# A change to a kernel

A Trainium2 kernel in Tile for eight cores. Each change is traced through the code before it is run; then its result is given, and at the end why.

## The inputs

From the reference program:

~~~python
D_MODEL = 1024
BATCH = 1
SEQ = 512
DEPTH = 2
CHUNK = 64
N_EVEN = (DEPTH + 1) // 2
N_ODD = DEPTH // 2
D_MIX = D_MODEL
D_A = D_MIX // 2
A_HEADS = 8
A_HEAD_DIM = D_A // A_HEADS
A_CONV = 4
LRU_C = 8.0
D_B = D_MIX // 2
B_GROUPS = 8
B_GROUP_DIM = D_B // B_GROUPS
SGU_BLOCK = 128
N_HEADS = 16
HEAD_DIM = D_MODEL // N_HEADS
N_PREV_CHUNKS = 8
BAND = (N_PREV_CHUNKS + 1) * CHUNK
MAX_REL = 256
N_REL = 2 * MAX_REL + 1
D_FF = 2752
FFN_CONV = 3
EPS = 1e-6
NEG_INF = -1e30
kernel_name = "hybrid_rglru_sgu_bandattn_convffn"
~~~

The reference program's inputs, by name, type and shape, before any split over the cores:

~~~text
x: bfloat16 [1, 512, 1024]
norm_ab: bfloat16 [1, 1024]
w_in_ab: bfloat16 [1, 1024, 2048]
lru_conv_w: bfloat16 [1, 4, 512]
lru_conv_b: bfloat16 [1, 512]
lru_gate_r_w: bfloat16 [1, 8, 64, 64]
lru_gate_r_b: bfloat16 [1, 512]
lru_gate_i_w: bfloat16 [1, 8, 64, 64]
lru_gate_i_b: bfloat16 [1, 512]
lru_lambda: bfloat16 [1, 512]
sgu_ln_g: bfloat16 [1, 512]
sgu_ln_b: bfloat16 [1, 512]
sgu_w: bfloat16 [1, 8, 128, 128]
sgu_b: bfloat16 [1, 8, 128]
w_out_ab: bfloat16 [1, 1024, 1024]
norm_attn: bfloat16 [1, 1024]
w_qkv: bfloat16 [1, 1024, 3072]
rel_bias: bfloat16 [1, 16, 513]
w_o: bfloat16 [1, 1024, 1024]
norm_ffn: bfloat16 [2, 1024]
ffn_w_up: bfloat16 [2, 1024, 5504]
ffn_conv_w: bfloat16 [2, 3, 5504]
ffn_conv_b: bfloat16 [2, 5504]
ffn_w_down: bfloat16 [2, 2752, 1024]
norm_final: bfloat16 [1024]
~~~

## The kernel

This version passes the check below. Parts that the changes do not touch are left out, as marked.

~~~python
from concourse import mybir
import concourse.bass as bass
from concourse.masks import make_identity
ALL8 = ("core_a", "core_b", "hbm")
GROUPS = [list(range(8))]
PIECES = [(0, 256), (256, 512)]
T = 512
KT = 8
FF = 344
FFT = [128, 128, 88]
PAD = 4
LRU_C = 8.0
EPS = 1e-6
BF = mybir.dt.bfloat16
F16 = mybir.dt.float16
F32 = mybir.dt.float32
F32R = mybir.dt.float32r
I32 = mybir.dt.int32
AF = mybir.ActivationFunctionType
ALU = mybir.AluOpType
AX = mybir.AxisListType
def input_shard_spec():
# ... lines 23 to 42 left out
class K:
    def __init__(self, tc, ins, outs):
        self.tc = tc
        self.nc = tc.nc
        self.ins = {k: v[:] for k, v in ins.items()}
        self.out = outs[0]
    def rstd(self, out, ms):
        self.nc.gpsimd.tensor_tensor(out, ms, self.powc[:, 0:1].broadcast_to(list(ms.shape)), ALU.pow)
    def row_bcast(self, rb, j, rstd):
        nc = self.nc
        s, e = PIECES[j]
        n = e - s
        nt = n // 128
        dg = self.work.tile([128, nt, 128], F32R, tag="dg", name="dg")
        psb = self.ps.tile([128, n], F32, tag="misc", bufs=3, name="psb")
        for t in range(nt):
            nc.vector.tensor_scalar(dg[:, t, :], self.ident[:], rstd[:, t : t + 1], None, ALU.mult)
            nc.tensor.matmul(
                psb[:, t * 128 : (t + 1) * 128], lhsT=self.ones_r[:], rhs=dg[:, t, :], start=True, stop=True
            )
        nc.scalar.copy(rb[:, PAD + s : PAD + e], psb[:])
    def load(self):
        nc, ins = self.nc, self.ins
        W = self.wpool
        dma = nc.sync.dma_start
        x = ins["x"][0]
        self.xin = W.tile([128, 4, 1024], BF, name="xin")
        self.w_in = W.tile([128, KT, 256], BF, name="w_in")
        self.w_in16 = W.tile([128, KT, 256], F16, name="w_in16")
        self.w_out = W.tile([128, KT, 128], BF, name="w_out")
        self.w_o = W.tile([128, KT, 128], BF, name="w_o")
        self.w_qkv = W.tile([128, KT, 3, 128], BF, name="w_qkv")
        self.w_up = [W.tile([128, KT, 2, FF], BF, name=f"w_up{l}") for l in range(2)]
        self.w_dn = [W.tile([128, 3, KT, 128], BF, name=f"w_dn{l}") for l in range(2)]
        self.xs = W.tile([128, 4, 128], BF, name="xs")
        self.prA = W.tile([16, 128], BF, name="prA")
        self.prB = W.tile([52, 128], BF, name="prB")
        self.gates = W.tile([65, 2, 64], BF, name="gates")
        self.sguw = W.tile([128, 128], BF, name="sguw")
        self.bsrow = W.tile([1, 128], BF, name="bsrow")
        self.lnb_b = W.tile([128, 64], BF, name="lnb_b")
        self.relraw = W.tile([2, 513], BF, name="relraw")
        self.reltab = W.tile([2, 640], BF, name="reltab")
        self.relr = W.tile([128, 2, 512], BF, name="relr")
        self.relw = W.tile([128, 2, 512], BF, name="relw")
        prA, prB = self.prA, self.prB
        for t in range(4):
            nc.scalar.dma_start(out=self.xin[:, t, :], in_=x[t * 128 : (t + 1) * 128, :])
        nc.vector.memset(prA[:], 0.0)
        nc.vector.memset(prB[:], 0.0)
        pid = nc.sync.partition_id()
        wi = ins["w_in_ab"][0]
        for g, src in enumerate((0, 2, 1, 3)):
            dma(
                out=self.w_in[:, :, g * 64 : (g + 1) * 64],
                in_=wi[:, bass.ds(pid * 64 + 512 * src, 64)].rearrange("(t p) c -> p t c", p=128),
            )
        g = nc.gpsimd.dma_start
        g(out=prA[0:8, :], in_=ins["norm_ab"][0].rearrange("(k p) -> k p", p=128))
        g(out=prA[8:12, 0:64], in_=ins["lru_conv_w"][0])
        g(out=prA[12:13, 0:64], in_=ins["lru_conv_b"])
        g(out=prA[13:14, 0:64], in_=ins["lru_lambda"])
        g(out=prA[14:15, 64:128], in_=ins["sgu_ln_g"])
        g(out=self.gates[0:64, 0, :], in_=ins["lru_gate_r_w"][0, 0])
        g(out=self.gates[0:64, 1, :], in_=ins["lru_gate_i_w"][0, 0])
        g(out=self.gates[64:65, 0, :], in_=ins["lru_gate_r_b"])
        g(out=self.gates[64:65, 1, :], in_=ins["lru_gate_i_b"])
        g(out=self.sguw[:], in_=ins["sgu_w"][0, 0])
        g(out=self.bsrow[:], in_=ins["sgu_b"][0])
        g(out=self.lnb_b[:], in_=ins["sgu_ln_b"].broadcast_to([128, 64]))
        dma(
            out=self.xs[:],
            in_=x[:, bass.ds(pid * 128, 128)].rearrange("(t p) c -> p t c", p=128),
        )
        dma(out=prB[48:49, :], in_=ins["norm_attn"])
        dma(out=prB[49:51, :], in_=ins["norm_ffn"])
        dma(out=prB[51:52, :], in_=ins["norm_final"].unsqueeze(0))
        wo = ins["w_out_ab"][0]
        dma(out=self.w_out[0:64, :, :], in_=wo[0:512, :].rearrange("(r p) c -> p r c", p=64))
        dma(out=self.w_out[64:128, :, :], in_=wo[512:1024, :].rearrange("(r p) c -> p r c", p=64))
        cw = ins["ffn_conv_w"].rearrange("l k (g c) -> (l k g) c", g=2)
        cb = ins["ffn_conv_b"].rearrange("l (g c) -> (l g) c", g=2)
        for t in range(3):
            off = pid * FF + t * 128
            dma(out=prB[t * 12 : t * 12 + 12, 0 : FFT[t]], in_=cw[:, bass.ds(off, FFT[t])])
            dma(out=prB[36 + t * 4 : 40 + t * 4, 0 : FFT[t]], in_=cb[:, bass.ds(off, FFT[t])])
        def ffn_up(l):
            for t in range(2):
                o = 2752 * t
                dma(
                    out=self.w_up[l][:, :, t, :],
                    in_=ins["ffn_w_up"][l, :, bass.ds(pid * FF + o, FF)].rearrange("(t p) c -> p t c", p=128),
                )
        def ffn_dn(l):
            wd = ins["ffn_w_down"][l].rearrange("(r q) c -> q r c", q=FF)
            for t in range(3):
                dma(
                    out=self.w_dn[l][0 : FFT[t], t, :, :],
                    in_=wd[t * 128 : t * 128 + FFT[t], :, :],
                )
        ffn_up(0)
        dma(out=self.relraw[:], in_=ins["rel_bias"][0])
# ... lines 145 to 154 left out
        scr = nc.dram_tensor("rel_scratch", [2, 640], BF)
        dma(out=scr[:, 0:639], in_=self.reltab[:, 0:639])
        for h in range(2):
            dma(out=self.relr[:, h, :], in_=bass.AP(scr, h * 640, [[1, 128], [1, 512]]))
        dma(out=self.w_o[:], in_=ins["w_o"][0].rearrange("(r p) c -> p r c", p=128))
        ffn_up(1)
        ffn_dn(1)
    def prep(self):
        nc = self.nc
        W = self.wpool
        self.ident = W.tile([128, 128], BF, name="ident")
        make_identity(nc, self.ident[:])
        self.ident16 = W.tile([128, 128], F16, name="ident16")
        nc.gpsimd.tensor_copy(self.ident16[:], self.ident[:])
        self.powc = W.tile([128, 2], F32, name="powc")
        nc.gpsimd.memset(self.powc[:, 0:1], -0.5)
        nc.gpsimd.memset(self.powc[:, 1:2], 0.5)
        self.ones = W.tile([128, 128], BF, name="ones")
        nc.gpsimd.memset(self.ones[:], 1.0)
        self.mean1 = W.tile([128, 1], BF, name="mean1")
        nc.gpsimd.memset(self.mean1[:], 1.0 / 1024)
        self.ones_r = W.tile([128, 128], F32R, name="ones_r")
        nc.gpsimd.memset(self.ones_r[:].bitcast(F32), 1.0)
        self.xT = W.tile([128, KT, PAD + T], BF, name="xT")
        nc.gpsimd.memset(self.xT[:, :, 0:PAD], 0.0)
        self.rb = [W.tile([128, PAD + T], F32, name=f"rb{i}") for i in range(2)]
        for b in self.rb:
            nc.gpsimd.memset(b[:, 0:PAD], 0.0)
        self.ac = W.tile([65, T], F16, name="ac")
        nc.gpsimd.memset(self.ac[64:65, :], 1.0)
        for st in range(2):
            nc.gpsimd.memset(self.x_recv[st][0][:, :, 0:1], 0.0)
    def prep2(self):
        nc = self.nc
        W = self.wpool
        pst = self.ps.tile([128, 16], BF, tag="misc", bufs=3, name="pst")
        nc.tensor.transpose(pst[:], self.prA[:], self.ident[0:16, 0:16])
        self.pa = W.tile([128, 16], F32, name="pa")
        nc.vector.tensor_copy(self.pa[:], pst[:])
        pa = self.pa
        for k in range(KT):
            nc.vector.tensor_scalar(self.w_in16[:, k, :], self.w_in[:, k, :], pa[:, k : k + 1], None, ALU.mult)
        nc.scalar.preload_act_table_set("natural_log_exp_and_others")
        sp = W.tile([64, 8], F32, name="sp")
        lam = pa[0:64, 13:14]
        nc.vector.tensor_scalar(sp[:, 0:1], lam, -1.0, None, ALU.mult)
        nc.vector.tensor_tensor(sp[:, 3:4], lam, sp[:, 0:1], ALU.min)
        nc.vector.tensor_scalar(sp[:, 4:5], sp[:, 0:1], 0.0, None, ALU.max)
        nc.scalar.activation(sp[:, 1:2], sp[:, 3:4], AF.Exp)
        nc.scalar.activation(sp[:, 2:3], sp[:, 1:2], AF.Ln, bias=1.0)
        nc.vector.tensor_tensor(sp[:, 6:7], sp[:, 4:5], sp[:, 2:3], ALU.add)
        nc.vector.tensor_scalar(sp[:, 5:6], sp[:, 6:7], 0.5 * LRU_C * 0.5, None, ALU.mult)
        nc.scalar.preload_act_table_set("gelu_apprx_tanh_and_others")
        self.sp = sp
        psw = self.ps.tile([128, 128], BF, tag="misc", bufs=3, name="psw")
        nc.tensor.transpose(psw[:], self.sguw[:], self.ident[:])
        self.swT = W.tile([128, 128], BF, name="swT")
        nc.vector.tensor_copy(self.swT[:], psw[:])
        nc.vector.memset(self.swT[64:128, 0:64], 0.0)
        psc = self.ps.tile([128, 128], F32, tag="misc", bufs=3, name="psc")
        nc.tensor.matmul(psc[64:128, :], lhsT=self.lnb_b[:], rhs=self.swT[:], start=True, stop=False)
        nc.tensor.matmul(
            psc[64:128, :], lhsT=self.ones[0:1, 0:64], rhs=self.bsrow[:], start=False, stop=True
        )
        self.sguC = W.tile([128, 128], F32, name="sguC")
        nc.vector.tensor_copy(self.sguC[64:128, :], psc[64:128, :])
    def prep_res(self):
        nc = self.nc
        self.xres = self.wpool.tile([128, T], F32, name="xres")
        psx = self.ps.tile([128, T], BF, tag="misc", bufs=3, name="psx")
        for t in range(4):
            nc.tensor.transpose(psx[:, t * 128 : (t + 1) * 128], self.xs[:, t, :], self.ident[:])
        nc.vector.tensor_copy(self.xres[:], psx[:])
        pst = self.ps.tile([128, 52], BF, tag="misc", bufs=3, name="pstb")
        nc.tensor.transpose(pst[:], self.prB[:], self.ident[0:52, 0:52])
        self.pc = self.wpool.tile([128, 52], F32, name="pc")
        nc.vector.tensor_copy(self.pc[:], pst[:])
        nc.vector.tensor_scalar(self.pc[:, 1:48:2], self.pc[:, 1:48:2], 0.5, None, ALU.mult)
    def prep_bias(self):
        nc = self.nc
        flip = self.wpool.tile([128, 128], BF, name="flip")
# ... lines 236 to 240 left out
        for h in range(2):
            psf = self.ps.tile([128, 512], F32, tag="misc", bufs=3, name="psf")
            nc.tensor.matmul(psf[:], lhsT=flip[:], rhs=self.relr[:, h, :], start=True, stop=True)
            nc.vector.tensor_copy(self.relw[:, h, :], psf[:])
        nc.vector.memset(self.relw[0:64, :, 448:512], -1e30)
    def first_norm(self, j):
        nc = self.nc
        s, e = PIECES[j]
        t0, t1 = s // 128, e // 128
        nt = t1 - t0
        n = e - s
        ss = self.small.tile([128, nt], F32, tag="fn_ss", name="ss")
        rstd = self.small.tile([128, nt], F32, tag="fn_r", name="rstd")
        for t in range(t0, t1):
            junk = self.work.tile([128, 1024], BF, tag="junk", bufs=1, name="junk")
            nc.scalar.activation(
                junk[:], self.xin[:, t, :], AF.Square, scale=1.0 / 32, accum_out=ss[:, t - t0 : t - t0 + 1]
            )
        nc.vector.tensor_scalar(ss[:], ss[:], EPS, None, ALU.add)
        self.rstd(rstd[:], ss[:])
        self.row_bcast(self.rb[1], j, rstd)
        kpb = 1024 // n
        for k0 in range(0, KT, kpb):
            pst = self.ps.tile([128, kpb, n], BF, tag="misc", bufs=3, name="pstx")
            for k in range(kpb):
                for t in range(nt):
                    nc.tensor.transpose(
                        pst[:, k, t * 128 : (t + 1) * 128],
                        self.xin[:, t0 + t, (k0 + k) * 128 : (k0 + k + 1) * 128],
                        self.ident[:],
                    )
            dst = self.xT[:, k0 : k0 + kpb, PAD + s : PAD + e]
            if (k0 // kpb) % 2 == 0:
                nc.scalar.copy(dst, pst[:])
            else:
                nc.vector.tensor_copy(dst, pst[:])
        return rstd
    def mixer_in(self, j, rstd):
        nc = self.nc
        s, e = PIECES[j]
        n = e - s
        nt = n // 128
        xT, rb = self.xT, self.rb[1]
        st = {}
        psv = self.ps.tile([128, nt, 64], F32, tag="acc", bufs=2, name="psv")
        for t in range(nt):
            for k in range(KT):
                nc.tensor.matmul(
                    psv[:, t, :],
                    lhsT=xT[:, k, PAD + s + t * 128 : PAD + s + (t + 1) * 128],
                    rhs=self.w_in16[:, k, 192:256],
                    start=k == 0,
                    stop=k == KT - 1,
                )
        psz = self.ps.tile([128, n + 3], F32, tag="up", bufs=3, name="psz")
        for k in range(KT):
            nc.tensor.matmul(
                psz[:], lhsT=self.w_in16[:, k, 0:128], rhs=xT[:, k, PAD + s - 3 : PAD + e],
                start=k == 0, stop=k == KT - 1,
            )
        psg = self.ps.tile([128, n], F32, tag="up", bufs=3, name="psg")
        for k in range(KT):
            nc.tensor.matmul(
                psg[0:64, :], lhsT=self.w_in16[:, k, 128:192], rhs=xT[:, k, PAD + s : PAD + e],
                start=k == 0, stop=k == KT - 1,
            )
        W = self.work
        gv = W.tile([128, nt, 64], F32, tag="gv", name="gv")
        for t in range(nt):
            nc.scalar.activation(gv[:, t, :], psv[:, t, :], AF.Gelu_apprx_tanh, scale=rstd[:, t : t + 1])
        lnst = self.keep.tile([128, nt, 6], F32, name=f"lnst{j}")
        for t in range(nt):
            nc.vector.bn_stats(lnst[:, t, :], gv[:, t, :])
        cc = self.cc
        recv = self.ln_recv[j]
        sem = self.sem()
        cc.remote_dma_broadcast_einops(
            recv[:], lnst[:].rearrange("p t f -> p (t f)"), remote_sem=sem, repeat="R p f -> S p R f"
        )
        cc.wait_inc(sem, 16, acquire=[recv[:]])
        pa = self.pa
        z = W.tile([128, n + 3], F32, tag="mz", name="mz")
        nc.vector.tensor_tensor(z[:], psz[:], rb[:, PAD + s - 3 : PAD + e], ALU.mult)
        zg = W.tile([64, n], F32, tag="mzg", name="mzg")
        nc.vector.tensor_tensor(zg[:], psg[0:64, :], rb[0:64, PAD + s : PAD + e], ALU.mult)
        c = W.tile([64, n], F32, tag="cva", bufs=1, name="cva")
        nc.scalar.activation(c[:], z[0:64, 3 : 3 + n], AF.Identity, bias=pa[0:64, 12:13], scale=pa[0:64, 11:12])
        c2 = W.tile([64, n], F32, tag="cvb", bufs=1, name="cvb")
        nc.vector.scalar_tensor_tensor(c2[:], z[0:64, 2 : 2 + n], pa[0:64, 10:11], c[:], ALU.mult, ALU.add)
        c3 = W.tile([64, n], F32, tag="cvc", bufs=1, name="cvc")
        nc.vector.scalar_tensor_tensor(c3[:], z[0:64, 1 : 1 + n], pa[0:64, 9:10], c2[:], ALU.mult, ALU.add)
        ac = self.ac
        nc.vector.scalar_tensor_tensor(ac[0:64, s:e], z[0:64, 0:n], pa[0:64, 8:9], c3[:], ALU.mult, ALU.add)
        psr = self.ps.tile([64, 2, n], F32, tag="misc", bufs=3, name="psr")
        for g in range(2):
            nc.tensor.matmul(psr[:, g, :], lhsT=self.gates[:, g, :], rhs=ac[:, s:e], start=True, stop=True)
        ga = W.tile([64, n], F32, tag="ga", name="ga")
        gu = W.tile([128, n], F32, tag="gu", name="gu")
        nc.scalar.activation(ga[:], zg[:], AF.Gelu_apprx_tanh)
        nc.scalar.activation(gu[64:128, :], z[64:128, 3 : 3 + n], AF.Gelu_apprx_tanh)
        th = W.tile([64, 2, n], F32, tag="th", name="th")
        nc.scalar.activation(th[:], psr[:], AF.Tanh, scale=0.5)
        tt = W.tile([64, n], F32, tag="tt", name="tt")
        nc.scalar.activation(tt[:], th[:, 0, :], AF.Tanh, bias=self.sp[:, 5:6], scale=self.sp[:, 5:6])
        st.update(ga=ga, gu=gu, th=th, tt=tt, gv=gv, recv=recv)
        self.mx[j] = st
    def mixer_sgu(self, j):
        nc = self.nc
        s, e = PIECES[j]
        n = e - s
        nt = n // 128
        W = self.work
        st = self.mx[j]
        mv = self.small.tile([128, nt, 2], F32, tag="mv", name="mv")
        rv = st["recv"][:].rearrange("p r (t f) -> p r t f", f=6)
        for t in range(nt):
            nc.vector.bn_aggr(mv[:, t, :], rv[:, :, t, :])
        rstd = self.small.tile([128, nt], F32, tag="lnr", name="lnr")
        nc.vector.tensor_scalar(rstd[:], mv[:, :, 1], EPS, None, ALU.add)
        self.rstd(rstd[:], rstd[:])
        vn = W.tile([128, nt, 64], F16, tag="vn", name="vn")
        for t in range(nt):
            nc.vector.tensor_scalar(
                vn[:, t, :], st["gv"][:, t, :], mv[:, t, 0:1], rstd[:, t : t + 1], ALU.subtract, ALU.mult
            )
        psm = self.ps.tile([128, n], F32, tag="misc", bufs=3, name="psm")
        for t in range(nt):
            nc.tensor.matmul(
                psm[64:128, t * 128 : (t + 1) * 128], lhsT=vn[:, t, :], rhs=self.swT[:], start=True, stop=True
            )
        y = self.ypay[j]
        m = W.tile([128, n], F32, tag="sgm", name="sgm")
        nc.vector.scalar_tensor_tensor(
            m[64:128, :].rearrange("p (t i) -> p t i", i=128),
            psm[64:128, :].rearrange("p (t i) -> p t i", i=128),
            self.pa[64:128, 14:15],
            self.sguC[64:128, :].unsqueeze(1).broadcast_to([64, nt, 128]),
            ALU.mult,
            ALU.add,
        )
        nc.vector.tensor_tensor(y[64:128, :], m[64:128, :], st["gu"][64:128, :], ALU.mult)
    def mixer_lru(self, j):
        nc = self.nc
        s, e = PIECES[j]
        n = e - s
        W = self.work
        st = self.mx[j]
        th, tt = st["th"], st["tt"]
        sq = W.tile([64, n], F32, tag="lsq", bufs=1, name="lsq")
        nc.vector.tensor_scalar(tt[:], tt[:], 0.0, None, ALU.max)
        nc.gpsimd.tensor_tensor(sq[:], tt[:], self.powc[0:64, 1:2].broadcast_to([64, n]), ALU.pow)
        den = W.tile([64, n], F32, tag="lden", bufs=1, name="lden")
        nc.vector.tensor_scalar(den[:], tt[:], 1.0, None, ALU.add)
        rc = W.tile([64, n], F32, tag="lrc", bufs=1, name="lrc")
        nc.vector.reciprocal(rc[:], den[:])
        a = W.tile([64, n], F32, tag="la", name="la")
        nc.vector.tensor_scalar(a[:], rc[:], 2.0, -1.0, ALU.mult, ALU.add)
        ix = W.tile([64, n], F32, tag="lix", bufs=1, name="lix")
        nc.vector.scalar_tensor_tensor(ix[:], th[:, 1, :], 1.0, self.ac[0:64, s:e], ALU.add, ALU.mult)
        ir = W.tile([64, n], F32, tag="lir", bufs=1, name="lir")
        nc.vector.tensor_tensor(ir[:], ix[:], rc[:], ALU.mult)
        u = W.tile([64, n], F32, tag="lu", bufs=1, name="lu")
        nc.vector.tensor_tensor(u[:], ir[:], sq[:], ALU.mult)
        h = self.hs
        init = 0.0 if s == 0 else h[:, s - 1 : s]
        nc.vector.tensor_tensor_scan(h[:, s:e], a[:], u[:], init, ALU.mult, ALU.add)
        y = self.ypay[j]
        nc.vector.tensor_tensor(y[0:64, :], h[:, s:e], st["ga"][:], ALU.mult)
        self.bcast(self.y_recv[j][:], y)
    def sem(self):
        self.nsem += 1
        return self.cc.sems[self.nsem - 1]
    def bcast(self, recv, src):
        sem = self.sem()
        self.cc.remote_dma_broadcast_einops(
            recv, src[:], remote_sem=sem, repeat="R p f -> S p R f"
        )
        self.cc.wait_inc(sem, 16, acquire=[recv])
    def proj_out(self, j, recv, w, stage, gcol):
        nc = self.nc
        s, e = PIECES[j]
        n = e - s
        ps = self.ps.tile([128, n], F32, tag="acc", bufs=2, name="pso")
        for r in range(8):
            nc.tensor.matmul(ps[:], lhsT=w[:, r, :], rhs=recv[:, r, :], start=r == 0, stop=r == 7)
        self.resid(j, ps, stage, gcol)
    def resid(self, j, ps, stage, gcol):
# ... lines 428 to 430 left out
        nt = n // 128
# ... lines 432 to 434 left out
        sq = self.work.tile([128, n], BF, tag="sq", name="sq")
        nc.scalar.activation(sq[:], xr, AF.Square)
        pay = self.xpay[stage][j]
        pss = self.ps.tile([128, nt], F32, tag="misc", bufs=3, name="pss")
# ... lines 439 to 445 left out
        else:
            xg = self.work.tile([128, n], BF, tag="xgf", name="xgf")
            nc.vector.tensor_scalar(xg[:], xr, g, None, ALU.mult)
            pst = self.ps.tile([128, n], BF, tag="misc", bufs=3, name="pstf")
# ... lines 450 to 456 left out
    def norm_stats(self, j, stage):
# ... lines 458 to 460 left out
        nt = n // 128
        recv = self.x_recv[stage][j]
        ss = self.small.tile([128, nt], F32, tag="nss", name="nss")
# ... lines 464 to 466 left out
        rstd = self.small.tile([128, nt], F32, tag="nrs", name="nrs")
        self.rstd(rstd[:], ss[:])
        return rstd
    def norm_in(self, j, stage):
        nc = self.nc
        s, e = PIECES[j]
        recv = self.x_recv[stage][j]
        if j > 0 and stage != 1:
            m = (PIECES[j - 1][1] - PIECES[j - 1][0]) // 2
            nc.vector.tensor_copy(recv[:, :, 0:1], self.x_recv[stage][j - 1][:, :, m : m + 1])
        rstd = self.norm_stats(j, stage)
        self.row_bcast(self.rb[stage % 2], j, rstd)
        return rstd
    def ffn_up(self, j, l, stage):
# ... lines 481 to 483 left out
        rb = self.rb[stage % 2]
        recv = self.x_recv[stage][j]
        W = self.work
        for t in range(3):
            m = FFT[t]
            res = []
            for g in range(2):
                ps = self.ps.tile([128, n + 2], F32, tag="up", bufs=3, name="psup")
                for k in range(KT):
                    nc.tensor.matmul(
                        ps[0:m, :],
                        lhsT=self.w_up[l][:, k, g, t * 128 : t * 128 + m],
                        rhs=recv[:, k, 0 : 1 + n // 2].bitcast(BF),
                        start=k == 0,
                        stop=k == KT - 1,
                    )
                def col(i):
                    c = t * 12 + (3 * l + i) * 2 + g if i < 3 else 36 + t * 4 + 2 * l + g
                    return self.pc[0:m, c : c + 1]
                z = W.tile([128, n + 2], F32, tag="fz", name="fz")
                nc.vector.tensor_tensor(z[0:m, :], ps[0:m, :], rb[0:m, PAD + s - 2 : PAD + e], ALU.mult)
                a = W.tile([128, n], F32, tag="fa", name="fa")
                nc.scalar.activation(
                    a[0:m, :], z[0:m, 2 : 2 + n], AF.Identity, bias=col(3), scale=col(2)
                )
                b = W.tile([128, n], F32, tag="fb", name="fb")
                nc.vector.scalar_tensor_tensor(
                    b[0:m, :], z[0:m, 1 : 1 + n], col(1), a[0:m, :], ALU.mult, ALU.add
                )
                c = W.tile([128, n], F32 if g == 0 else F16, tag=f"fc{g}", name="fc")
                nc.vector.scalar_tensor_tensor(
                    c[0:m, :], z[0:m, 0:n], col(0), b[0:m, :], ALU.mult, ALU.add
                )
                res.append(c)
            gt, ut = res
            th = W.tile([128, n], F32, tag="fth", name="fth")
            nc.scalar.activation(th[0:m, :], gt[0:m, :], AF.Tanh, scale=0.5)
            sg = W.tile([128, n], F16, tag="fsg", name="fsg")
            nc.vector.scalar_tensor_tensor(sg[0:m, :], th[0:m, :], 1.0, gt[0:m, :], ALU.add, ALU.mult)
            h = self.hpay[l][j][t]
            nc.vector.tensor_tensor(h[:], sg[0:m, :], ut[0:m, :], ALU.mult)
            self.bcast(self.h_recv[l][j][t][:], h)
    def ffn_down(self, j, l, stage, gcol):
# ... lines 527 to 529 left out
        ps = self.ps.tile([128, n], F32, tag="acc", bufs=2, name="psd")
# ... lines 531 to 539 left out
    def qkv(self, j, stage, rstd):
# ... lines 541 to 543 left out
        rb = self.rb[stage % 2][:, PAD + s : PAD + e]
        xg = self.x_recv[stage][j]
        for i, dst in enumerate((self.qT, self.kT)):
            ps = self.ps.tile([128, n], F32, tag="acc", bufs=2, name="psqk")
# ... lines 548 to 556 left out
        for t in range(s // 128, e // 128):
            ps = self.ps.tile([128, 128], F32, tag="acc", bufs=2, name="psv2")
# ... lines 559 to 565 left out
    def attn(self, j):
        nc = self.nc
        s, e = PIECES[j]
        W = self.work
        o = self.opay[j]
        for qt in range(s // 128, e // 128):
            w = (qt + 1) * 128
            pso = self.ps.tile([128, 128], F32, tag="acc", bufs=2, name="psov")
            for h in range(2):
                hp = slice(h * 64, (h + 1) * 64)
                pss = self.ps.tile([128, w], F32, tag="up", bufs=3, name="pssc")
# ... lines 577 to 580 left out
                sb = W.tile([128, 512], F32, tag="asb", name="asb")
                mx = self.small.tile([128, 4], F32, tag="amx", name="amx")
# ... lines 583 to 587 left out
                p = W.tile([128, 512], F16, tag="ap", name="ap")
# ... lines 589 to 591 left out
                pst = self.ps.tile([128, 512], F16, tag="misc", bufs=3, name="pstp")
# ... lines 593 to 596 left out
                pt = W.tile([128, 512], F16, tag="apt", name="apt")
# ... lines 598 to 608 left out
    def final(self, j):
# ... lines 610 to 612 left out
        nt = n // 128
        recv = self.x_recv[3][j]
        rstd = self.norm_stats(j, 3)
        for t in range(nt):
            fo = self.work.tile([128, 8, 128], BF, tag="asb", name="fo")
# ... lines 618 to 623 left out
    def build(self):
        tc, nc = self.tc, self.nc
        NP = len(PIECES)
        self.nsem = 0
        self.mx = [None] * NP
# ... lines 629 to 634 left out
        ):
            kp = self.keep
            ln = [e - s for s, e in PIECES]
            self.ln_recv = [kp.tile([128, 8, ln[j] // 128 * 6], F32, name=f"lnr{j}") for j in range(NP)]
            self.ypay = [kp.tile([128, ln[j]], F16, name=f"yp{j}") for j in range(NP)]
            self.y_recv = [kp.tile([128, 8, ln[j]], F16, name=f"yr{j}") for j in range(NP)]
            xw = [n // 2 + n // 128 for n in ln]
            self.xpay = [[kp.tile([128, xw[j]], F32, name=f"xp{st}_{j}") for j in range(NP)] for st in range(4)]
            xr = [[kp.tile([128, 8, 1 + xw[j]], F32, name=f"xr{st}_{j}") for j in range(NP)] for st in range(2)]
            self.x_recv = [xr[0], xr[1], xr[0], xr[1]]
            self.hpay = [[[kp.tile([FFT[t], ln[j]], F16, name=f"hp{l}_{j}_{t}") for t in range(3)] for j in range(NP)] for l in range(2)]
            hr = [[kp.tile([FFT[t], 8, ln[j]], F16, name=f"hr{j}_{t}") for t in range(3)] for j in range(NP)]
            self.h_recv = [hr, hr]
            self.opay = [kp.tile([128, ln[j]], F16, name=f"op{j}") for j in range(NP)]
            self.o_recv = self.y_recv
            self.qT = kp.tile([128, T], F16, name="qT")
            self.kT = kp.tile([128, T], F16, name="kT")
            self.vt = kp.tile([128, 4, 128], F16, name="vt")
            self.hs = kp.tile([64, T], F32, name="hs")
            shared = [*self.ln_recv, *self.y_recv]
            shared = [t[:] for t in shared]
            for st in range(2):
                shared += [t[:, :, 1:] for t in self.x_recv[st]]
            for j in range(NP):
                shared += [t[:] for t in hr[j]]
            nsem = (1 + 1 + 4 + 6 + 1) * NP
            with tc.collective(replica_groups=GROUPS, shared_outs=shared, sems=nsem) as self.cc:
                P = range(NP)
                self.prep()
                self.load()
                self.prep2()
                for j in P:
                    rstd = self.first_norm(j)
                    self.mixer_in(j, rstd)
                    self.mixer_sgu(j)
                    self.mixer_lru(j)
                self.prep_res()
                for j in P:
                    self.proj_out(j, self.y_recv[j], self.w_out, 0, 49)
                for j in P:
                    self.norm_in(j, 0)
# ... lines 676 to 690 left out
                for j in P:
                    self.final(j)
def kernel(tc, ins, outs):
    K(tc, ins, outs).build()
~~~

## The check

Each version is built for the chip and then run in the instruction-level simulator with its race detector on. The run must end, and the outputs must be finite and agree with the reference within bounds. A version can fail by a data race, a semaphore race, a deadlock, NaN or inf, wrong values, a read of memory that it has not written, or a refusal by the build. The simulator fills memory that was never written with NaN and refuses most reads of bytes that still belong to an earlier tile. Tile gives a tile its slot at its first write; tiles of one tag take their slots in the order in which the code first writes them, while other ready work may be reordered; a deadlock over slots is found when the kernel is built.

## Change 1, to the kernel above

~~~diff
--- before.py
+++ after.py
@@ -75,7 +75,8 @@
         self.w_up = [W.tile([128, KT, 2, FF], BF, name=f"w_up{l}") for l in range(2)]
         self.w_dn = [W.tile([128, 3, KT, 128], BF, name=f"w_dn{l}") for l in range(2)]
         self.xs = W.tile([128, 4, 128], BF, name="xs")
-        self.prA = W.tile([16, 128], BF, name="prA")
+        self.prA = W.tile([8, 128], BF, name="prA")
+        self.prN = W.tile([8, 128], BF, name="prN")
         self.prB = W.tile([52, 128], BF, name="prB")
         self.gates = W.tile([65, 2, 64], BF, name="gates")
         self.sguw = W.tile([128, 128], BF, name="sguw")
@@ -86,10 +87,12 @@
         self.relr = W.tile([128, 2, 512], BF, name="relr")
         self.relw = W.tile([128, 2, 512], BF, name="relw")
         prA, prB = self.prA, self.prB
-        for t in range(4):
-            nc.scalar.dma_start(out=self.xin[:, t, :], in_=x[t * 128 : (t + 1) * 128, :])
+        adma = nc.scalar.dma_start
         nc.vector.memset(prA[:], 0.0)
         nc.vector.memset(prB[:], 0.0)
+        for t in range(4):
+            adma(out=self.xin[:, t, :], in_=x[t * 128 : (t + 1) * 128, :])
+        dma(out=self.prN[:], in_=ins["norm_ab"][0].rearrange("(k p) -> k p", p=128))
         pid = nc.sync.partition_id()
         wi = ins["w_in_ab"][0]
         for g, src in enumerate((0, 2, 1, 3)):
@@ -97,12 +100,11 @@
                 out=self.w_in[:, :, g * 64 : (g + 1) * 64],
                 in_=wi[:, bass.ds(pid * 64 + 512 * src, 64)].rearrange("(t p) c -> p t c", p=128),
             )
+        adma(out=prA[0:4, 0:64], in_=ins["lru_conv_w"][0])
+        adma(out=prA[4:5, 0:64], in_=ins["lru_conv_b"])
+        adma(out=prA[5:6, 0:64], in_=ins["lru_lambda"])
+        adma(out=prA[6:7, 64:128], in_=ins["sgu_ln_g"])
         g = nc.gpsimd.dma_start
-        g(out=prA[0:8, :], in_=ins["norm_ab"][0].rearrange("(k p) -> k p", p=128))
-        g(out=prA[8:12, 0:64], in_=ins["lru_conv_w"][0])
-        g(out=prA[12:13, 0:64], in_=ins["lru_conv_b"])
-        g(out=prA[13:14, 0:64], in_=ins["lru_lambda"])
-        g(out=prA[14:15, 64:128], in_=ins["sgu_ln_g"])
         g(out=self.gates[0:64, 0, :], in_=ins["lru_gate_r_w"][0, 0])
         g(out=self.gates[0:64, 1, :], in_=ins["lru_gate_i_w"][0, 0])
         g(out=self.gates[64:65, 0, :], in_=ins["lru_gate_r_b"])
@@ -166,9 +168,10 @@
         make_identity(nc, self.ident[:])
         self.ident16 = W.tile([128, 128], F16, name="ident16")
         nc.gpsimd.tensor_copy(self.ident16[:], self.ident[:])
-        self.powc = W.tile([128, 2], F32, name="powc")
+        self.powc = W.tile([128, 1], F32, name="powc")
         nc.gpsimd.memset(self.powc[:, 0:1], -0.5)
-        nc.gpsimd.memset(self.powc[:, 1:2], 0.5)
+        self.tiny = W.tile([64, 1], F32, name="tiny")
+        nc.gpsimd.memset(self.tiny[:], 1e-30)
         self.ones = W.tile([128, 128], BF, name="ones")
         nc.gpsimd.memset(self.ones[:], 1.0)
         self.mean1 = W.tile([128, 1], BF, name="mean1")
@@ -187,24 +190,34 @@
     def prep2(self):
         nc = self.nc
         W = self.wpool
-        pst = self.ps.tile([128, 16], BF, tag="misc", bufs=3, name="pst")
-        nc.tensor.transpose(pst[:], self.prA[:], self.ident[0:16, 0:16])
-        self.pa = W.tile([128, 16], F32, name="pa")
+        pst = self.ps.tile([128, 8], BF, tag="misc", bufs=3, name="pstn")
+        nc.tensor.transpose(pst[:], self.prN[:], self.ident[0:8, 0:8])
+        self.pn = W.tile([128, 8], F32, name="pn")
+        nc.vector.tensor_copy(self.pn[:], pst[:])
+        for k in range(KT):
+            nc.vector.tensor_scalar(
+                self.w_in16[:, k, :], self.w_in[:, k, :], self.pn[:, k : k + 1], None, ALU.mult
+            )
+    def prep3(self):
+        nc = self.nc
+        W = self.wpool
+        pst = self.ps.tile([128, 8], BF, tag="misc", bufs=3, name="pst")
+        nc.tensor.transpose(pst[:], self.prA[:], self.ident[0:8, 0:8])
+        self.pa = W.tile([128, 8], F32, name="pa")
         nc.vector.tensor_copy(self.pa[:], pst[:])
         pa = self.pa
-        for k in range(KT):
-            nc.vector.tensor_scalar(self.w_in16[:, k, :], self.w_in[:, k, :], pa[:, k : k + 1], None, ALU.mult)
-        nc.scalar.preload_act_table_set("natural_log_exp_and_others")
         sp = W.tile([64, 8], F32, name="sp")
-        lam = pa[0:64, 13:14]
+        lam = pa[0:64, 5:6]
         nc.vector.tensor_scalar(sp[:, 0:1], lam, -1.0, None, ALU.mult)
         nc.vector.tensor_tensor(sp[:, 3:4], lam, sp[:, 0:1], ALU.min)
         nc.vector.tensor_scalar(sp[:, 4:5], sp[:, 0:1], 0.0, None, ALU.max)
+        nc.scalar.preload_act_table_set("natural_log_exp_and_others")
         nc.scalar.activation(sp[:, 1:2], sp[:, 3:4], AF.Exp)
         nc.scalar.activation(sp[:, 2:3], sp[:, 1:2], AF.Ln, bias=1.0)
+        nc.scalar.preload_act_table_set("gelu_apprx_tanh_and_others")
         nc.vector.tensor_tensor(sp[:, 6:7], sp[:, 4:5], sp[:, 2:3], ALU.add)
-        nc.vector.tensor_scalar(sp[:, 5:6], sp[:, 6:7], 0.5 * LRU_C * 0.5, None, ALU.mult)
-        nc.scalar.preload_act_table_set("gelu_apprx_tanh_and_others")
+        nc.vector.tensor_scalar(sp[:, 5:6], sp[:, 6:7], 0.25 * LRU_C, None, ALU.mult)
+        nc.vector.tensor_scalar(sp[:, 7:8], sp[:, 6:7], -0.5 * LRU_C, None, ALU.mult)
         self.sp = sp
         psw = self.ps.tile([128, 128], BF, tag="misc", bufs=3, name="psw")
         nc.tensor.transpose(psw[:], self.sguw[:], self.ident[:])
@@ -243,22 +256,30 @@
             nc.tensor.matmul(psf[:], lhsT=flip[:], rhs=self.relr[:, h, :], start=True, stop=True)
             nc.vector.tensor_copy(self.relw[:, h, :], psf[:])
         nc.vector.memset(self.relw[0:64, :, 448:512], -1e30)
-    def first_norm(self, j):
+    def first_stats(self, j):
         nc = self.nc
         s, e = PIECES[j]
         t0, t1 = s // 128, e // 128
         nt = t1 - t0
-        n = e - s
         ss = self.small.tile([128, nt], F32, tag="fn_ss", name="ss")
         rstd = self.small.tile([128, nt], F32, tag="fn_r", name="rstd")
         for t in range(t0, t1):
-            junk = self.work.tile([128, 1024], BF, tag="junk", bufs=1, name="junk")
-            nc.scalar.activation(
-                junk[:], self.xin[:, t, :], AF.Square, scale=1.0 / 32, accum_out=ss[:, t - t0 : t - t0 + 1]
-            )
+            acc = ss[:, t - t0 : t - t0 + 1]
+            junk = self.work.tile([128, 1024], BF, tag=f"junk{t % 2}", bufs=1, name="junk")
+            if t % 2 == 0:
+                nc.scalar.activation(junk[:], self.xin[:, t, :], AF.Square, scale=1.0 / 32, accum_out=acc)
+            else:
+                nc.vector.tensor_tensor_reduce(
+                    junk[:], self.xin[:, t, :], self.xin[:, t, :], 1.0 / 1024, 0.0, ALU.mult, ALU.add, acc
+                )
         nc.vector.tensor_scalar(ss[:], ss[:], EPS, None, ALU.add)
         self.rstd(rstd[:], ss[:])
-        self.row_bcast(self.rb[1], j, rstd)
+        return rstd
+    def first_T(self, j):
+        nc = self.nc
+        s, e = PIECES[j]
+        n = e - s
+        t0, nt = s // 128, n // 128
         kpb = 1024 // n
         for k0 in range(0, KT, kpb):
             pst = self.ps.tile([128, kpb, n], BF, tag="misc", bufs=3, name="pstx")
@@ -274,13 +295,12 @@
                 nc.scalar.copy(dst, pst[:])
             else:
                 nc.vector.tensor_copy(dst, pst[:])
-        return rstd
-    def mixer_in(self, j, rstd):
+    def mixer_mm(self, j):
         nc = self.nc
         s, e = PIECES[j]
         n = e - s
         nt = n // 128
-        xT, rb = self.xT, self.rb[1]
+        xT = self.xT
         st = {}
         psv = self.ps.tile([128, nt, 64], F32, tag="acc", bufs=2, name="psv")
         for t in range(nt):
@@ -304,109 +324,118 @@
                 psg[0:64, :], lhsT=self.w_in16[:, k, 128:192], rhs=xT[:, k, PAD + s : PAD + e],
                 start=k == 0, stop=k == KT - 1,
             )
+        self.mx[j] = dict(psv=psv, psz=psz, psg=psg)
+    def mixer_v(self, j, rstd):
+        nc = self.nc
+        s, e = PIECES[j]
+        n = e - s
+        nt = n // 128
+        st = self.mx[j]
         W = self.work
         gv = W.tile([128, nt, 64], F32, tag="gv", name="gv")
         for t in range(nt):
-            nc.scalar.activation(gv[:, t, :], psv[:, t, :], AF.Gelu_apprx_tanh, scale=rstd[:, t : t + 1])
+            nc.scalar.activation(gv[:, t, :], st["psv"][:, t, :], AF.Gelu_apprx_tanh, scale=rstd[:, t : t + 1])
         lnst = self.keep.tile([128, nt, 6], F32, name=f"lnst{j}")
         for t in range(nt):
             nc.vector.bn_stats(lnst[:, t, :], gv[:, t, :])
-        cc = self.cc
-        recv = self.ln_recv[j]
-        sem = self.sem()
-        cc.remote_dma_broadcast_einops(
-            recv[:], lnst[:].rearrange("p t f -> p (t f)"), remote_sem=sem, repeat="R p f -> S p R f"
-        )
-        cc.wait_inc(sem, 16, acquire=[recv[:]])
-        pa = self.pa
+        self.bcast(self.ln_recv[j][:], lnst[:].rearrange("p t f -> p (t f)"))
+        st["gv"] = gv
+    def mixer_conv(self, j):
+        nc = self.nc
+        s, e = PIECES[j]
+        n = e - s
+        st = self.mx[j]
+        W = self.work
+        rb, pa = self.rb[1], self.pa
         z = W.tile([128, n + 3], F32, tag="mz", name="mz")
-        nc.vector.tensor_tensor(z[:], psz[:], rb[:, PAD + s - 3 : PAD + e], ALU.mult)
+        nc.vector.tensor_tensor(z[:], st["psz"][:], rb[:, PAD + s - 3 : PAD + e], ALU.mult)
+        c = W.tile([64, n], F32, tag="cva", bufs=1, name="cva")
+        nc.scalar.activation(c[:], z[0:64, 3 : 3 + n], AF.Identity, bias=pa[0:64, 4:5], scale=pa[0:64, 3:4])
         zg = W.tile([64, n], F32, tag="mzg", name="mzg")
-        nc.vector.tensor_tensor(zg[:], psg[0:64, :], rb[0:64, PAD + s : PAD + e], ALU.mult)
-        c = W.tile([64, n], F32, tag="cva", bufs=1, name="cva")
-        nc.scalar.activation(c[:], z[0:64, 3 : 3 + n], AF.Identity, bias=pa[0:64, 12:13], scale=pa[0:64, 11:12])
+        nc.vector.tensor_tensor(zg[:], st["psg"][0:64, :], rb[0:64, PAD + s : PAD + e], ALU.mult)
         c2 = W.tile([64, n], F32, tag="cvb", bufs=1, name="cvb")
-        nc.vector.scalar_tensor_tensor(c2[:], z[0:64, 2 : 2 + n], pa[0:64, 10:11], c[:], ALU.mult, ALU.add)
+        nc.vector.scalar_tensor_tensor(c2[:], z[0:64, 2 : 2 + n], pa[0:64, 2:3], c[:], ALU.mult, ALU.add)
         c3 = W.tile([64, n], F32, tag="cvc", bufs=1, name="cvc")
-        nc.vector.scalar_tensor_tensor(c3[:], z[0:64, 1 : 1 + n], pa[0:64, 9:10], c2[:], ALU.mult, ALU.add)
+        nc.vector.scalar_tensor_tensor(c3[:], z[0:64, 1 : 1 + n], pa[0:64, 1:2], c2[:], ALU.mult, ALU.add)
         ac = self.ac
-        nc.vector.scalar_tensor_tensor(ac[0:64, s:e], z[0:64, 0:n], pa[0:64, 8:9], c3[:], ALU.mult, ALU.add)
-        psr = self.ps.tile([64, 2, n], F32, tag="misc", bufs=3, name="psr")
-        for g in range(2):
-            nc.tensor.matmul(psr[:, g, :], lhsT=self.gates[:, g, :], rhs=ac[:, s:e], start=True, stop=True)
+        nc.vector.scalar_tensor_tensor(ac[0:64, s:e], z[0:64, 0:n], pa[0:64, 0:1], c3[:], ALU.mult, ALU.add)
         ga = W.tile([64, n], F32, tag="ga", name="ga")
         gu = W.tile([128, n], F32, tag="gu", name="gu")
         nc.scalar.activation(ga[:], zg[:], AF.Gelu_apprx_tanh)
         nc.scalar.activation(gu[64:128, :], z[64:128, 3 : 3 + n], AF.Gelu_apprx_tanh)
-        th = W.tile([64, 2, n], F32, tag="th", name="th")
+        st.update(ga=ga, gu=gu)
+    def mixer_gates(self, j):
+        nc = self.nc
+        s, e = PIECES[j]
+        n = e - s
+        st = self.mx[j]
+        W = self.work
+        sp = self.sp
+        psr = self.ps.tile([64, 2, n], F32, tag="misc", bufs=3, name="psr")
+        for g in range(2):
+            nc.tensor.matmul(psr[:, g, :], lhsT=self.gates[:, g, :], rhs=self.ac[:, s:e], start=True, stop=True)
+        th = W.tile([64, 2, n], F32, tag="th", bufs=1, name="th")
         nc.scalar.activation(th[:], psr[:], AF.Tanh, scale=0.5)
-        tt = W.tile([64, n], F32, tag="tt", name="tt")
-        nc.scalar.activation(tt[:], th[:, 0, :], AF.Tanh, bias=self.sp[:, 5:6], scale=self.sp[:, 5:6])
-        st.update(ga=ga, gu=gu, th=th, tt=tt, gv=gv, recv=recv)
-        self.mx[j] = st
-    def mixer_sgu(self, j):
-        nc = self.nc
-        s, e = PIECES[j]
-        n = e - s
-        nt = n // 128
-        W = self.work
-        st = self.mx[j]
-        mv = self.small.tile([128, nt, 2], F32, tag="mv", name="mv")
-        rv = st["recv"][:].rearrange("p r (t f) -> p r t f", f=6)
-        for t in range(nt):
-            nc.vector.bn_aggr(mv[:, t, :], rv[:, :, t, :])
-        rstd = self.small.tile([128, nt], F32, tag="lnr", name="lnr")
-        nc.vector.tensor_scalar(rstd[:], mv[:, :, 1], EPS, None, ALU.add)
-        self.rstd(rstd[:], rstd[:])
-        vn = W.tile([128, nt, 64], F16, tag="vn", name="vn")
-        for t in range(nt):
-            nc.vector.tensor_scalar(
-                vn[:, t, :], st["gv"][:, t, :], mv[:, t, 0:1], rstd[:, t : t + 1], ALU.subtract, ALU.mult
-            )
-        psm = self.ps.tile([128, n], F32, tag="misc", bufs=3, name="psm")
-        for t in range(nt):
-            nc.tensor.matmul(
-                psm[64:128, t * 128 : (t + 1) * 128], lhsT=vn[:, t, :], rhs=self.swT[:], start=True, stop=True
-            )
-        y = self.ypay[j]
-        m = W.tile([128, n], F32, tag="sgm", name="sgm")
-        nc.vector.scalar_tensor_tensor(
-            m[64:128, :].rearrange("p (t i) -> p t i", i=128),
-            psm[64:128, :].rearrange("p (t i) -> p t i", i=128),
-            self.pa[64:128, 14:15],
-            self.sguC[64:128, :].unsqueeze(1).broadcast_to([64, nt, 128]),
-            ALU.mult,
-            ALU.add,
-        )
-        nc.vector.tensor_tensor(y[64:128, :], m[64:128, :], st["gu"][64:128, :], ALU.mult)
-    def mixer_lru(self, j):
-        nc = self.nc
-        s, e = PIECES[j]
-        n = e - s
-        W = self.work
-        st = self.mx[j]
-        th, tt = st["th"], st["tt"]
+        tt = W.tile([64, n], F32, tag="tt", bufs=1, name="tt")
+        nc.scalar.activation(tt[:], th[:, 0, :], AF.Tanh, bias=sp[:, 5:6], scale=sp[:, 5:6])
+        nc.scalar.preload_act_table_set("natural_log_exp_and_others")
+        a = W.tile([64, n], F32, tag="la", bufs=1, name="la")
+        nc.scalar.activation(a[:], th[:, 0, :], AF.Exp, bias=sp[:, 7:8], scale=sp[:, 7:8])
+        lg = W.tile([64, n], F32, tag="llg", bufs=1, name="llg")
+        nc.scalar.activation(lg[:], tt[:], AF.Ln, bias=self.tiny[:], scale=0.25)
         sq = W.tile([64, n], F32, tag="lsq", bufs=1, name="lsq")
-        nc.vector.tensor_scalar(tt[:], tt[:], 0.0, None, ALU.max)
-        nc.gpsimd.tensor_tensor(sq[:], tt[:], self.powc[0:64, 1:2].broadcast_to([64, n]), ALU.pow)
-        den = W.tile([64, n], F32, tag="lden", bufs=1, name="lden")
-        nc.vector.tensor_scalar(den[:], tt[:], 1.0, None, ALU.add)
-        rc = W.tile([64, n], F32, tag="lrc", bufs=1, name="lrc")
-        nc.vector.reciprocal(rc[:], den[:])
-        a = W.tile([64, n], F32, tag="la", name="la")
-        nc.vector.tensor_scalar(a[:], rc[:], 2.0, -1.0, ALU.mult, ALU.add)
+        nc.scalar.activation(sq[:], lg[:], AF.Exp, scale=0.5)
+        if j < len(PIECES) - 1:
+            nc.scalar.preload_act_table_set("gelu_apprx_tanh_and_others")
+        else:
+            nc.scalar.preload_act_table_set("exp_and_others")
         ix = W.tile([64, n], F32, tag="lix", bufs=1, name="lix")
         nc.vector.scalar_tensor_tensor(ix[:], th[:, 1, :], 1.0, self.ac[0:64, s:e], ALU.add, ALU.mult)
-        ir = W.tile([64, n], F32, tag="lir", bufs=1, name="lir")
-        nc.vector.tensor_tensor(ir[:], ix[:], rc[:], ALU.mult)
+        ia = W.tile([64, n], F32, tag="lia", bufs=1, name="lia")
+        nc.vector.scalar_tensor_tensor(ia[:], a[:], 1.0, ix[:], ALU.add, ALU.mult)
         u = W.tile([64, n], F32, tag="lu", bufs=1, name="lu")
-        nc.vector.tensor_tensor(u[:], ir[:], sq[:], ALU.mult)
+        nc.vector.tensor_tensor(u[:], ia[:], sq[:], ALU.mult)
         h = self.hs
         init = 0.0 if s == 0 else h[:, s - 1 : s]
         nc.vector.tensor_tensor_scan(h[:, s:e], a[:], u[:], init, ALU.mult, ALU.add)
         y = self.ypay[j]
         nc.vector.tensor_tensor(y[0:64, :], h[:, s:e], st["ga"][:], ALU.mult)
         self.bcast(self.y_recv[j][:], y)
+    def mixer_sgu(self, j):
+        nc = self.nc
+        s, e = PIECES[j]
+        n = e - s
+        nt = n // 128
+        W = self.work
+        st = self.mx[j]
+        mv = self.small.tile([128, nt, 2], F32, tag="mv", name="mv")
+        rv = self.ln_recv[j][:].rearrange("p r (t f) -> p r t f", f=6)
+        for t in range(nt):
+            nc.vector.bn_aggr(mv[:, t, :], rv[:, :, t, :])
+        rstd = self.small.tile([128, nt], F32, tag="lnr", name="lnr")
+        nc.vector.tensor_scalar(rstd[:], mv[:, :, 1], EPS, None, ALU.add)
+        self.rstd(rstd[:], rstd[:])
+        vn = W.tile([128, nt, 64], F16, tag="vn", name="vn")
+        for t in range(nt):
+            nc.vector.tensor_scalar(
+                vn[:, t, :], st["gv"][:, t, :], mv[:, t, 0:1], rstd[:, t : t + 1], ALU.subtract, ALU.mult
+            )
+        psm = self.ps.tile([128, n], F32, tag="misc", bufs=3, name="psm")
+        for t in range(nt):
+            nc.tensor.matmul(
+                psm[64:128, t * 128 : (t + 1) * 128], lhsT=vn[:, t, :], rhs=self.swT[:], start=True, stop=True
+            )
+        y = self.ypay[j]
+        m = W.tile([128, n], F32, tag="sgm", name="sgm")
+        nc.vector.scalar_tensor_tensor(
+            m[64:128, :].rearrange("p (t i) -> p t i", i=128),
+            psm[64:128, :].rearrange("p (t i) -> p t i", i=128),
+            self.pa[64:128, 6:7],
+            self.sguC[64:128, :].unsqueeze(1).broadcast_to([64, nt, 128]),
+            ALU.mult,
+            ALU.add,
+        )
+        nc.vector.tensor_tensor(y[64:128, :], m[64:128, :], st["gu"][64:128, :], ALU.mult)
     def sem(self):
         self.nsem += 1
         return self.cc.sems[self.nsem - 1]
@@ -500,20 +529,20 @@
                 def col(i):
                     c = t * 12 + (3 * l + i) * 2 + g if i < 3 else 36 + t * 4 + 2 * l + g
                     return self.pc[0:m, c : c + 1]
-                z = W.tile([128, n + 2], F32, tag="fz", name="fz")
+                z = W.tile([128, n + 2], F16, tag="fz", name="fz")
                 nc.vector.tensor_tensor(z[0:m, :], ps[0:m, :], rb[0:m, PAD + s - 2 : PAD + e], ALU.mult)
-                a = W.tile([128, n], F32, tag="fa", name="fa")
+                a = W.tile([128, n], F16, tag="fa", name="fa")
                 nc.scalar.activation(
                     a[0:m, :], z[0:m, 2 : 2 + n], AF.Identity, bias=col(3), scale=col(2)
                 )
-                b = W.tile([128, n], F32, tag="fb", name="fb")
+                b = W.tile([128, n], F16, tag="fb", name="fb")
+                nc.scalar.activation(b[0:m, :], z[0:m, 1 : 1 + n], AF.Copy, scale=col(1))
+                c0 = W.tile([128, n], F16, tag="fc0", name="fc0")
                 nc.vector.scalar_tensor_tensor(
-                    b[0:m, :], z[0:m, 1 : 1 + n], col(1), a[0:m, :], ALU.mult, ALU.add
-                )
-                c = W.tile([128, n], F32 if g == 0 else F16, tag=f"fc{g}", name="fc")
-                nc.vector.scalar_tensor_tensor(
-                    c[0:m, :], z[0:m, 0:n], col(0), b[0:m, :], ALU.mult, ALU.add
-                )
+                    c0[0:m, :], z[0:m, 0:n], col(0), a[0:m, :], ALU.mult, ALU.add
+                )
+                c = W.tile([128, n], F16, tag=f"fd{g}", name="fd")
+                nc.vector.tensor_tensor(c[0:m, :], c0[0:m, :], b[0:m, :], ALU.add)
                 res.append(c)
             gt, ut = res
             th = W.tile([128, n], F32, tag="fth", name="fth")
@@ -662,12 +691,25 @@
                 P = range(NP)
                 self.prep()
                 self.load()
-                self.prep2()
-                for j in P:
-                    rstd = self.first_norm(j)
-                    self.mixer_in(j, rstd)
-                    self.mixer_sgu(j)
-                    self.mixer_lru(j)
+                with tc.manual_schedule(engines={mybir.EngineType.Activation}):
+                    self.prep2()
+                    r0 = self.first_stats(0)
+                    self.first_T(0)
+                    self.prep3()
+                    r1 = self.first_stats(1)
+                    self.first_T(1)
+                    self.row_bcast(self.rb[1], 0, r0)
+                    self.mixer_mm(0)
+                    self.row_bcast(self.rb[1], 1, r1)
+                    self.mixer_v(0, r0)
+                    self.mixer_conv(0)
+                    self.mixer_mm(1)
+                    self.mixer_v(1, r1)
+                    self.mixer_gates(0)
+                    self.mixer_sgu(0)
+                    self.mixer_conv(1)
+                    self.mixer_gates(1)
+                    self.mixer_sgu(1)
                 self.prep_res()
                 for j in P:
                     self.proj_out(j, self.y_recv[j], self.w_out, 0, 49)
~~~

### Trace

1. The hunks, in order.
- load: `prA` shrinks to [8,128] and `prN` [8,128] is new. The `xin` DMAs move after the two memsets. `norm_ab` goes to `prN` by `dma`, and four small DMAs move to the scalar queue with rows 0:7.
- prep: `powc` loses column 1; `tiny` [64,1] is new.
- prep2/prep3: `pn` holds 8 norm columns, `pa` holds 8 columns, `sp[:, 7:8]` is new.
- first_norm splits into `first_stats` (tags junk0, junk1) and `first_T`.
- mixer_in splits into `mixer_mm`, `mixer_v`, `mixer_conv` and the head of `mixer_gates`. The body of `mixer_lru` joins `mixer_gates`, now with Exp/Ln. `mixer_sgu` moves below it in the file.
- ffn_up: F16 tiles, tags fz, fa, fb, fc0, fd0, fd1.
- build: a `manual_schedule` on the Activation engine and a new call order.

2. Parameter rows. Do the indices follow the move? Conv weights move from rows 8:12 to 0:4, bias from 12 to 4, lambda from 13 to 5, and the ln gain from 14 to 6. The readers use `pa[0:64, 3:4]` down to `0:1` for the taps, `4:5` for the bias, `5:6` for `lam` and `pa[64:128, 6:7]`. All agree. `prA` is zeroed by `nc.vector.memset(prA[:], 0.0)` before the DMAs in code, and Tile orders that overlap, so row 7 and the unused halves are zeros. `prN` is filled in full by its one DMA: 8 rows of 128 from 1024 values. Both transposes use `ident[0:8, 0:8]`, which fits an 8-partition input.

3. Does anything still read `powc[:, 1:2]`? Its printed reader was the old square root, now removed; `rstd` takes column 0. `tiny` is written on 64 partitions and read as the bias of a 64-partition Ln.

4. Recurrence algebra. The old form had x = 2·sp6·(th+1), tt = tanh(x) and a = 2/(1+tt) − 1 = exp(−2x). The new `sp[:, 7:8]` is −4·sp6, so Exp(th·sp7 + sp7) = exp(−4·sp6·(th+1)), which matches. The old u was ix·sqrt(tt)/(1+tt). Since 1/(1+tt) = (a+1)/2, u = ix·(a+1)·0.5·sqrt(tt). The new `sq` is exp(0.5·ln(0.25·tt + 1e-30)) = 0.5·sqrt(tt), so the values agree. At tt = 0 the bias keeps Ln finite. The Trainium skill's page on ScalarE activation LUTs says exp and ln share `natural_log_exp_and_others`, the set loaded there.

5. PSUM slots under the new order. `acc` has 2, `up` 3, `misc` 3. `mixer_mm(0)` takes acc 1 and up 1 and 2. `mixer_v(0)` reads psv and `mixer_conv(0)` reads psz and psg before `mixer_mm(1)` in code. `mixer_mm(1)` takes acc 2, up 3, and then up 1 again after conv(0) has read psz. No cycle there. In bytes, psz is 259·4 = 1036 and psr is 2·256·4 = 2048, each within one bank.

6. `r0` and `r1` under tag fn_r. `first_stats(1)` writes r1, and the manual Activation order puts the scalar copy of `row_bcast(self.rb[1], 1, r1)`, which needs r1, before `mixer_v(0, r0)` reads r0, so two slots are needed. The pool line for `small` lies in the omitted part of build, so nothing is concluded. `th`, `tt` and `la` with bufs=1 are all consumed inside `mixer_gates(0)`, ahead of `mixer_gates(1)`.

7. Does `row_bcast(self.rb[1], 1, r1)`, placed before `mixer_conv(0)`, spoil piece 0? It writes columns 260:516. Conv(0) reads `rb[:, PAD + s - 3 : PAD + e]`, columns 1:260. They are disjoint. Conv(1) reads 257:516, written by both calls. `first_T(1)` writes xT 260:516 while `mixer_mm(0)` reads 1:260, disjoint too.

8. Who writes the payload that each broadcast sends? `ypay[j]` is [128, 256] F16. Its printed writers are `y[0:64, :]` at the end of `mixer_gates`, and `nc.vector.tensor_tensor(y[64:128, :], m[64:128, :], st["gu"][64:128, :], ALU.mult)` at the end of `mixer_sgu`. Before the change the calls ran `self.mixer_sgu(j)` and then `self.mixer_lru(j)`, and the latter ended with `self.bcast(self.y_recv[j][:], y)`. Both halves were therefore written first.

9. In the new code that `bcast` line is the last line of `mixer_gates`, and `mixer_sgu` has no broadcast. The calls run `self.mixer_gates(0)`, `self.mixer_sgu(0)`, `self.mixer_conv(1)`, `self.mixer_gates(1)`, `self.mixer_sgu(1)`. For j = 0, gates writes partitions 0:64, then bcast reads `src[:]`, all 128 partitions. Only afterwards does sgu(0) write 64:128. j = 1 repeats this.

10. Could the scheduler place the sgu write ahead of the broadcast? Tile takes dependencies from code order. The broadcast is the earlier reader and the sgu product the later writer, so the edge is write-after-read: the write waits for the send. The manual schedule names only the Activation engine and does not invert that edge. Could another printed line fill 64:128 first? prep memsets xT, rb, ac and the first column of x_recv, not ypay; each ypay tile has its own name in the keep pool. So 64·256·2 = 32 KiB per piece is sent while unwritten.

11. Where do those bytes go? `y_recv[j][64:128]` meets `w_out[64:128]` in `proj_out`, whose matmuls contract all 128 partitions. Any NaN fill would spread to every output row. The read itself comes earlier, at the DMA source.

12. Remaining places. LN broadcasts: lnst is filled by `bn_stats` for both t before `bcast`, and 12 F32 columns match `ln_recv`. Semaphores: two per piece as before, in an identical order on every core. ffn_up: a + col0·z0 in c0, then col1·z1 added, the same sum in F16. The Copy activation with a per-partition scale is an ACTIVATE form whose builder acceptance the Trainium skill does not settle. `tensor_tensor_reduce` uses 1/1024, equal to (1/32)².

13. Weighing. The early broadcast is certain on every schedule and on every core, for both pieces. The fn_r slot count and the Copy operand are only unknowns. The forecast is a failure at the first y broadcast, as a read of ypay partitions 64:128 that nothing has written. NaN in the output would be its consequence if the read itself were let through.

Verdict before the run: it reads memory that it has not written, or goes out of bounds (chance of passing: 3 in 100).

### Result

The version read memory that it had not written, or went out of bounds.

~~~text
concourse.bass_interp.WorkerFailure: Worker process crashed during simulation: 1 (exit code 1), 2 (exit code 1), 3 (exit code 1), 4 (exit code 1), 5 (exit code 1), 7 (exit code 1), 8 (exit code 1)
Worker 1 raised RuntimeError: Attempt to read data for sbuf tensor yp0_111 (id: 8) accessed memory that's partially uninitialized
(The other workers' errors are in this exception's `raised`, and on stderr.)
~~~

## Trying a fix

Steps 8 to 10 already found this: `yp0_111` is `ypay[0]`, and its unwritten part is partitions 64:128. The send must follow both writers, so it moves to the end of `mixer_sgu`, keeping the new call order and mending piece 1 too.

~~~diff
--- before.py
+++ after.py
@@ -401,5 +401,4 @@
         y = self.ypay[j]
         nc.vector.tensor_tensor(y[0:64, :], h[:, s:e], st["ga"][:], ALU.mult)
-        self.bcast(self.y_recv[j][:], y)
     def mixer_sgu(self, j):
         nc = self.nc
@@ -437,4 +436,5 @@
         )
         nc.vector.tensor_tensor(y[64:128, :], m[64:128, :], st["gu"][64:128, :], ALU.mult)
+        self.bcast(self.y_recv[j][:], y)
     def sem(self):
         self.nsem += 1
~~~

Both halves of each payload now precede its send in code, so Tile orders the read after both writes. Semaphore order stays ln0, ln1, y0, y1, with no extra semaphore or tile. The crash came before the later code ran: a `Copy` with a column scale, F16 tiles in `ffn_up`, and piece 1's Ln, whose input lost its clamp at zero, could still fail. The build already passed, so slots are unlikely to deadlock. Chance of passing: 84 in 100.

The patched version passed the check.

The pass confirms that both payloads are whole when sent, and that nothing the crash hid fails the check, the `Copy` scale, F16 tiles and piece 1's unclamped Ln input included; the patched version was not run on a chip. It cures the fault: the same single send per piece moves. It gives up only a send ahead of `mixer_sgu`, which could never have been complete. No other printed place needs mending.

## Why change 1 failed

The deciding rule, from the check, is that memory which was never written may not be read as the source of a broadcast such as this one. Tile takes its dependencies from code order, so a later write cannot feed an earlier send. Before the change, `self.mixer_sgu(j)` ran ahead of `self.mixer_lru(j)`.

On a chip the result would be wrong (not run): no printed line sends the sgu half again, so peers would multiply stale SBUF bytes by `w_out[64:128]`.

The trace in hindsight. Steps 8 to 10 decided it, and they hold.

The doubts of step 12 on the Copy scale and of step 6 on the `fn_r` slots are closed for the check by the patched version, which leaves those lines alone and passes.

To carry over. When a broadcast is reordered against code that fills part of its payload tile, list the writers of every partition range sent and check that each precedes the broadcast in code.
